# A change to a kernel

A Trainium2 kernel in raw Bass. Each change is traced through the code before it is run; then its result is given, and at the end why.

## The inputs

From the reference program:

~~~python
D_MODEL = 1024
BATCH = 1
SEQ = 128
DEPTH = 1
DEC_BATCH = 1
DEC_SEQ = 1024
PAST_LEN = 256
GRID_W = 64
W_A = 256
W_B = 256
W_C = 512
HEAD_C = 64
H_C = W_C // HEAD_C
D_MIX = W_A + W_B + W_C
CONV_A = 3
CONV_B = 31
LORA_W = 64
LORA_A = 64
N_DIR = 2
OFF_B = 4 * W_A
OFF_C = OFF_B + 3 * W_B
SHIFT_W = 3 * W_C + N_DIR * LORA_W + N_DIR * LORA_A
OFF_G = OFF_C + SHIFT_W
D_IN = OFF_G + W_C
RMS_EPS = 1e-6
LN_EPS = 1e-5
GN_EPS = 64e-5
kernel_name = "hybrid_conv_rwkv7_flow_step"
_drawn_inputs = setup_inputs
def setup_inputs(seed: int = 0) -> dict:
    key = jax.random.key(seed)
    ks = jax.random.split(key, 32)
    nrm = lambda i, shape, s: jax.random.normal(ks[i], shape, jnp.float32) * s
    L = DEPTH
    return {
        'x_prompt': nrm(0, (BATCH, SEQ, D_MODEL), 1.0),
        'x_sample': nrm(1, (DEC_BATCH, DEC_SEQ, D_MODEL), 1.0),
        'c': nrm(2, (DEC_BATCH, D_MODEL), 1.0),
        'state_rwkv': nrm(3, (DEC_BATCH, DEPTH, N_DIR, H_C, HEAD_C, HEAD_C), 0.3),
        'c_ctx': nrm(4, (D_MODEL,), 1.0),
        'ada_w': nrm(5, (L, D_MODEL, 3 * D_MODEL), 0.5 * D_MODEL ** -0.5),
        'ada_b': nrm(6, (L, 3 * D_MODEL), 0.02),
        'g_pre': 1.0 + nrm(7, (L, D_MODEL), 0.05),
        'g_post': 1.0 + nrm(8, (L, D_MODEL), 0.05),
        'w_in': nrm(9, (L, D_MODEL, D_IN), D_MODEL ** -0.5),
        'conv_a': nrm(10, (L, CONV_A, W_A), CONV_A ** -0.5),
        'conv_b': nrm(11, (L, CONV_B, W_B), CONV_B ** -0.5),
        'conv_b_bias': nrm(12, (L, W_B), 0.02),
        'ln_b_g': 1.0 + nrm(13, (L, W_B), 0.05),
        'ln_b_b': nrm(14, (L, W_B), 0.02),
        'mu': jax.random.uniform(ks[15], (L, SHIFT_W), jnp.float32, 0.1, 0.9),
        'w0': jax.random.uniform(ks[16], (L, N_DIR, W_C), jnp.float32, -4.0, 1.0),
        'w2': nrm(17, (L, N_DIR, LORA_W, W_C), 0.1 * LORA_W ** -0.5),
        'a0': nrm(18, (L, N_DIR, W_C), 0.5),
        'a2': nrm(19, (L, N_DIR, LORA_A, W_C), 0.1 * LORA_A ** -0.5),
        'k_k': 0.85 + nrm(20, (L, W_C), 0.05),
        'k_a': 1.0 + nrm(21, (L, W_C), 0.05),
        'r_k': nrm(22, (L, H_C, HEAD_C), 0.1),
        'gn_g': 1.0 + nrm(23, (L, W_C), 0.05),
        'gn_b': nrm(24, (L, W_C), 0.02),
        'w_out': nrm(25, (L, D_MIX, D_MODEL), D_MIX ** -0.5),
    }
def setup_inputs(seed=0):
    import zlib
    import numpy as np
    out = dict(_drawn_inputs(seed))
    spreads = {}
    factors = {'state_rwkv': 7.734,
     'g_post': 3.986,
     'conv_b_bias': 8.0,
     'ln_b_g': 8.0,
     'ln_b_b': 49.869,
     'w2': 4.072,
     'gn_g': 5.306,
     'gn_b': 24.182}
    for name, (base, spread) in spreads.items():
        noise = np.random.default_rng([zlib.crc32(name.encode()), seed]).standard_normal(out[name].shape)
        drawn = base * np.exp(spread * noise) if base else spread * noise
        out[name] = __import__('jax').numpy.asarray(drawn.astype(out[name].dtype))
    for name, factor in factors.items():
        out[name] = (out[name] * factor).astype(out[name].dtype)
    return out
~~~

## The kernel

This version passes the check below. Parts that the changes do not touch are left out, as marked.

~~~python
from contextlib import ExitStack
import concourse.bass as bass
from concourse import mybir
ALU = mybir.AluOpType
ACT = mybir.ActivationFunctionType
F32 = mybir.dt.float32
F32R = mybir.dt.float32r
P = 128
D_MODEL = 1024
KT = D_MODEL // P
SEQ, DEC_SEQ = 128, 1024
GRID_W = 64
ROWS = DEC_SEQ // GRID_W
TP, TS = 2, 132
W = TS + DEC_SEQ + 2
NB = 3
NC = W // NB
# ... lines 18 to 20 left out
C = 64
PAIRS = 4
LEVELS = 6
UNROLL = 4
E_HALF = 0.6065306597126334
RMS_EPS, LN_EPS, GN_EPS, KK_EPS = 1e-6, 1e-5, 64e-5, 1e-12
VEC_ROWS = {}
# ... lines 28 to 31 left out
    VEC_ROWS[_name] = (_n, _rows)
# ... lines 33 to 37 left out
TILES = [kind for kind, _ in PIECES for _ in range(2)]
MIX0 = TILES.index("mix")
MIXES = TILES.count("mix")
RING = 3
# ... lines 42 to 46 left out
HT_BANKS = [(k, TP, P, 0, 0) for k in range(KT)] + \
           [(k, TS + 512 * g, 512, 1 + 4 * g, 1) for g in range(2) for k in range(KT)]
def hybrid_step_kernel(nc, x_prompt, x_sample, c, state_rwkv, c_ctx, ada_w, ada_b, g_pre, g_post, w_in,
# ... lines 50 to 52 left out
    with ctx:
# ... lines 54 to 66 left out
        ps = ctx.enter_context(nc.psum_tensor("ps", [P, 8, 512], F32))
# ... lines 68 to 119 left out
        DIRS = range(2)
# ... lines 121 to 146 left out
        l_kb = [ssem(f"keys_by_token_{d}") for d in DIRS]
# ... lines 148 to 154 left out
        l_Y = [ssem(f"inverse_transposed_ready_{d}") for d in DIRS]
# ... lines 156 to 159 left out
        l_rh = [ssem(f"rhs_copied_{d}") for d in DIRS]
        l_U = [ssem(f"u_multiplied_{d}") for d in DIRS]
        l_uc = [ssem(f"u_copied_{d}") for d in DIRS]
        l_S = [ssem(f"outputs_multiplied_{d}") for d in DIRS]
# ... lines 164 to 177 left out
        hi_of_h = rounded("input_rounded", hT_at, KT, W)
        lo_full = [kkT[:, k, :] if k < 4 else lo2[:, k - 4, :] for k in range(KT)]
        lo_of_h = [kk_r[:, k, :] if k < 4 else lo2_r[:, k - 4, :] for k in range(KT)]
# ... lines 181 to 196 left out
        s_vec = sem1("vectors_landed")
# ... lines 198 to 205 left out
        s_hs = [sem1("hT_rest_by_pool"), sem1("hT_rest_by_dve")]
# ... lines 207 to 226 left out
        s_z = sem1("tile_projected")
# ... lines 228 to 238 left out
        s_cv = sem1("conv_b_done")
# ... lines 240 to 260 left out
        def zbanks(j):
            return ps[:, NB * (j % 2):NB * (j % 2) + NB, 0:NC]
        def as3(a):
            return a.rearrange("p (n w) -> p n w", n=NB)
# ... lines 265 to 270 left out
        with nc.Block() as block:
            @block.sync
            def _(sp):
# ... lines 274 to 279 left out
                for name, (r0, n) in VEC_ROWS.items():
                    sp.dma_start(va[r0:r0 + n, :], flat(given[name]).rearrange("(r p) -> r p", p=P)).then_inc(s_vec, 16)
                sp.dma_start(vb[0:N_CB, :], conv_b.rearrange("a j (h p) -> (a j h) p", p=P)).then_inc(s_vec, 16)
# ... lines 283 to 285 left out
                for n, (kind, k) in enumerate(LOADS):
                    if n >= RING:
                        before, m = LOADS[n - RING]
                        used, per = {"ada": (s_wu, 1), "gate": (s_gu, 1), "z": (s_z, 2)}[before]
# ... lines 290 to 296 left out
                    else:
                        at = 256 * PIECES[k][1]
                        sp.dma_start(slot.rearrange("p (k n) -> p k n", k=KT),
# ... lines 300 to 312 left out
                    if (kind, k) == ("z", MIX0 // 2 + RING):
                        spill(0, ya, s_ya, 2, s_sa)
                    if (kind, k) == ("z", MIX0 // 2 + RING + 1):
# ... lines 316 to 321 left out
            def _(pool):
# ... lines 323 to 344 left out
                for d in range(2):
                    for half in range(2):
                        r = slice(64 * half, 64 * half + 64)
# ... lines 348 to 356 left out
                for a in (0, TS - 2, W - 2):
                    for v, n in ((hi_of_h, KT), (kk_r, 4), (lo2_r, 4)):
                        last = pool.tensor_copy(v[:, :, a:a + 2], kn[:, 0:2 * n].rearrange("p (k c) -> p k c", c=2))
                last.then_inc(s_const, 1)
                for n in range(0, len(HT_BANKS), 2):
                    k, at, w, _, s = HT_BANKS[n]
                    pool.wait_ge(s_hf, n + 1)
                    pool.tensor_tensor(lo_of_h[k][:, at:at + w], lo_full[k][:, at:at + w], hi_of_h[:, k, at:at + w].bitcast(F32),
                                       ALU.subtract).then_inc(s_hs[0], 1)
# ... lines 366 to 370 left out
                for j in range(len(TILES)):
                    if j % 2 == 0 and j // 2 + 1 < len(PIECES):
                        split_rest(j // 2 + 1)
                    m = j - MIX0
                    if m >= 0:
                        if m:
                            pool.wait_ge(s_mix, m)
                        pool.wait_ge(s_raw, m + 1)
                        pool.tensor_tensor(nsum[:, 1:W - 1], raw[:, m % 2, 0:W - 2], raw[:, m % 2, 2:W], ALU.add).then_inc(s_sum, 1)
                pool.wait_ge(s_z, len(TILES))
                pool.memset(hT[:, :, :], 0.0).then_inc(s_zero, 1)
# ... lines 382 to 387 stand in the diff
                act.dma_start(w2s[:, :], w2.rearrange("a n r d -> (a n r) d")).then_inc(s_w2, 16)
                act.dma_start(a2s[:, :], a2.rearrange("a n r d -> (a n r) d")).then_inc(s_w2, 16)
                act.wait_ge(s_vc, 1)
                act.activation(small[:, 18:34], vec[:, 0:16], ACT.Tanh, scale=0.5).then_inc(s_tm, 1)
                for i in range(9):
                    if i in (0, 1, 5):
# ... lines 394 to 400 left out
                for n in range(len(HT_BANKS)):
                    k, at, w, _, s = HT_BANKS[n]
# ... lines 403 to 405 left out
                def round_weights(p):
                    n = LOADS.index(("z", p))
                    act.wait_ge(s_wl[n % RING], 16 * (n // RING + 1))
                    if p >= 2:
                        act.wait_ge(s_z, 2 * (p - 1))
                    act.activation(w_round[:, p % 2, :], ring[:, n % RING, :], ACT.Copy).then_inc(s_wh, 1)
                def kk_norm(a):
                    act.wait_ge(s_mix, 5 + a)
                    act.wait_ge(s_sa, 16)
                    if a:
                        act.wait_ge(s_ks, NB * a)
                    act.activation(zc[:, 17, :], kT[:, a, :], ACT.Square, scale=col("k_k", a)).then_inc(s_kq, 1)
                    r = slice(32 * a, 32 * a + 32)
                    for n in range(NB):
                        act.wait_ge(s_ks, NB * a + n + 1)
                        act.activation(kn[r, n * NC:(n + 1) * NC], ps[r, 6 + n % 2, 0:NC], ACT.Sqrt,
                                       bias=epst[r, 2:3]).then_inc(s_kd, 1)
                def layer_norm():
                    for n in range(NB):
                        cut = slice(n * NC, (n + 1) * NC)
                        act.wait_ge(s_lx, n + 1)
                        act.activation(T[:, 2:4, cut], T[:, 0:2, cut], ACT.Square).then_inc(s_lq, 1)
                        act.wait_ge(s_lv, n + 1)
                        act.activation(raw[:, 0, cut], ps[:, 7, 0:NC], ACT.Sqrt, bias=epst[:, 1:2]).then_inc(s_ls, 1)
                    for g in range(2):
                        act.wait_ge(s_lr, g + 1)
                        act.activation(T[:, 2 + g, :], T[:, g, :], ACT.Tanh, scale=0.5).then_inc(s_lt, 1)
                round_weights(0)
                for j, kind in enumerate(TILES):
# ... lines 435 to 438 left out
                    if kind in ("u2", "gb", "ga", "gc", "xa", "mix"):
                        act.wait_ge(s_z, j + 1)
# ... lines 441 to 457 left out
                        if i >= 2:
                            act.wait_ge(s_sum, i - 1)
                        act.activation(as3(dest(i)), z, ACT.Copy, scale=omu[:, i:i + 1])
                        act.activation(as3(raw[:, i % 2, :]), z, ACT.Copy).then_inc(s_raw, 1)
                    elif kind == "gc":
                        act.activation(as3(T[:, 4 + i, :]), z, ACT.Tanh, scale=0.5).then_inc(s_th, 1)
                    if j == MIX0 - 1:
                        layer_norm()
                    if MIX0 + 5 <= j <= MIX0 + 8:
                        kk_norm(j - MIX0 - 5)
                    if j == MIX0 + 13:
                        act.wait_ge(s_mix, 13)
                        act.activation(lwT, lwT, ACT.Tanh).then_inc(s_lwt, 1)
            @block.tensor
            def _(pe):
                pe.wait_ge(s_const, 1)
                pe.wait_ge(s_vec, 16 * (len(VEC_ROWS) + 1))
                pe.transpose(ps[:, 6, 0:N_VEC], va[0:N_VEC, :], eye[0:N_VEC, 0:N_VEC]).then_inc(s_vt, 1)
                pe.transpose(ps[:, 7, 0:N_CB], vb[0:N_CB, :], eye[0:N_CB, 0:N_CB]).then_inc(s_vt, 1)
                pe.wait_ge(s_smod, 1)
                mods = smod[:, :].rearrange("p (s k) -> p k s", k=KT)
                for k in range(KT):
                    pe.wait_ge(s_wl[k % RING], 16 * (k // RING + 1))
                    for b in range(4):
                        last = pe.matmul(ps[0:2, b, :], mods[:, k, :], ring[:, k % RING, 512 * b:512 * b + 512],
                                         start=(k == 0), stop=(k == KT - 1))
                    last.then_inc(s_wu, 1)
                pe.wait_ge(s_row, 1)
                for m in range(16):
                    last = pe.transpose(ps[:, 4, 2 * m:2 * m + 2], row[:, P * m:P * m + P], eye[0:2, 0:2])
                last.then_inc(s_at, 1)
                pe.wait_ge(s_xn, 9)
                for n, (k, at, w, i0, _) in enumerate(HT_BANKS):
                    if n == 4:
                        pe.wait_ge(s_sc, 1)
                    if n >= 8:
                        pe.wait_ge(s_hf, n - 7)
# ... lines 495 to 508 stand in the diff
                        pe.matmul(ps[:, 7, 0:NC], ones[:, :], T[:, 2, cut], start=True, stop=False)
                        pe.matmul(ps[:, 7, 0:NC], ones[:, :], T[:, 3, cut], start=False, stop=True).then_inc(s_lv, 1)
                def kk_norm(a):
                    pe.wait_ge(s_kq, a + 1)
                    for n in range(NB):
                        if n == 2:
                            pe.wait_ge(s_kd, NB * a + 1)
                        elif a:
                            pe.wait_ge(s_kd, NB * a)
                        pe.matmul(ps[32 * a:32 * a + 32, 6 + n % 2, 0:NC], heads[:, 48:80], zc[:, 17, n * NC:(n + 1) * NC],
# ... lines 519 to 526 stand in the diff
                    w_hi = w_round[:, p % 2, :].rearrange("p (k n) -> p k n", k=KT)
                    w_lo = w_rest[:, LOADS.index(("z", p)) % RING, :].rearrange("p (k n) -> p k n", k=KT)
                    if j % 2 == 0:
                        pe.wait_ge(s_wh, p + 1)
                        pe.wait_ge(s_wo1, p + 1)
                    if j >= 2:
# ... lines 533 to 543 stand in the diff
                            if k % 2 == 0:
                                pe.wait_ge(s_wl[n % RING], 16 * (n // RING + 1))
                            for b in range(2):
                                at = D_MODEL * (k % 2) + 512 * b
                                last = pe.matmul(ps[0:2, 6 + b, :], mods[:, k, :], ring[:, n % RING, at:at + 512],
# ... lines 549 to 558 stand in the diff
                    for n in range(NB):
                        at = NB * a + n
                        if at >= 2:
                            pe.wait_ge(s_kn, at - 1)
                        pe.matmul(ps[:, 6 + at % 2, 0:NC], back[r, :], kn[r, n * NC:(n + 1) * NC],
                                  start=True, stop=True).then_inc(s_kp, 1)
            @block.vector
            def _(dve):
# ... lines 567 to 589 left out
                dve.wait_ge(s_wu, KT)
# ... lines 591 to 594 left out
                dve.tensor_copy(shf[:, :, :], cols4[:, 0:KT, :])
                dve.scalar_tensor_tensor(out=scl[:, :, :], in0=cols4[:, KT:, :], scalar=1.0,
                                         in1=cols("g_pre").unsqueeze(2).to_broadcast([P, KT, 2]),
                                         op0=ALU.add, op1=ALU.mult).then_inc(s_sc, 1)
                dve.wait_ge(s_sc, 1)
                for n in range(len(HT_BANKS)):
                    k, at, w, _, s = HT_BANKS[n]
# ... lines 602 to 604 left out
                    if n % 2:
                        dve.wait_ge(s_hf, n + 1)
                        dve.tensor_tensor(lo_of_h[k][:, at:at + w], lo_full[k][:, at:at + w], hi_of_h[:, k, at:at + w].bitcast(F32),
                                          ALU.subtract).then_inc(s_hs[1], 1)
                def conv_taps(g, first, last):
                    x, o = T[:, 2 + g, :], T[:, 4 + g, :]
                    order = [CONV_B // 2] + [t for t in range(CONV_B) if t != CONV_B // 2]
                    for t in order[first:last]:
# ... lines 613 to 617 left out
                        for at, n, step in ((TP, SEQ, 1), (TS, ROWS, GRID_W)):
# ... lines 619 to 621 left out
                            a, b = at + lo * step, at + hi * step
                            done = dve.scalar_tensor_tensor(out=o[:, a:b], in0=x[:, a + off * step:b + off * step], scalar=w,
                                                            in1=o[:, a:b], op0=ALU.mult, op1=ALU.add)
                        if t == order[-1]:
                            done.then_inc(s_cv, 1)
# ... lines 627 to 639 left out
                def layer_norm():
                    for n in range(NB):
                        cut = slice(n * NC, (n + 1) * NC)
                        dve.wait_ge(s_lm, n + 1)
                        dve.tensor_tensor(T[:, 0:2, cut], T[:, 4:6, cut],
                                          ps[:, 6, 0:NC].unsqueeze(1).to_broadcast([P, 2, NC]), ALU.subtract).then_inc(s_lx, 1)
                        dve.wait_ge(s_ls, n + 1)
                        link(dve.reciprocal(raw[:, 0, cut], raw[:, 0, cut]))
                        link(dve.tensor_tensor(T[:, 0:2, cut], T[:, 0:2, cut],
                                               raw[:, 0, cut].unsqueeze(1).to_broadcast([P, 2, NC]), ALU.mult))
                    for g in range(2):
                        dve.tensor_scalar(T[:, g, :], T[:, g, :], col("ln_b_g", g), col("ln_b_b", g),
                                          ALU.mult, ALU.add).then_inc(s_lr, 1)
                    for g in range(2):
                        dve.wait_ge(s_lt, g + 1)
                        link(dve.scalar_tensor_tensor(out=T[:, 2 + g, :], in0=T[:, 2 + g, :], scalar=1.0, in1=T[:, g, :],
                                                      op0=ALU.add, op1=ALU.mult))
                        dve.scalar_tensor_tensor(out=T[:, 6 + g, :], in0=T[:, 2 + g, :], scalar=0.25, in1=T[:, 6 + g, :],
                                                 op0=ALU.mult, op1=ALU.mult).then_inc(s_yb, 1)
                for j, kind in enumerate(TILES):
                    h, z = j % 2, zbanks(j)
                    i = j - TILES.index(kind)
                    if j == 2 * GATE_AFTER + 1:
                        dve.wait_ge(s_gu, KT // 2)
                        link(dve.tensor_tensor(grow, ps[0:2, 6:8, :].rearrange("p b n -> p (b n)"), grow, ALU.add))
                        dve.tensor_tensor(grow, grow, gpost, ALU.mult).then_inc(s_gr, 1)
                    if kind in ("u1", "gb", "cg", "bg", "ga", "gc"):
                        dve.wait_ge(s_z, j + 1)
# ... lines 668 to 690 left out
                    elif kind == "ga":
# ... lines 692 to 695 left out
                        dve.tensor_tensor(ya[:, h, :], ya[:, h, :], xa[:, 2 + h, :], ALU.mult).then_inc(s_ya, 1)
                        if h:
                            layer_norm()
                    elif kind == "mix":
                        dve.wait_ge(s_sum, i + 1)
# ... lines 701 to 707 stand in the diff
                        dve.wait_ge(s_th, i + 1)
                        dve.scalar_tensor_tensor(out=as3(T[:, 4 + i, :]), in0=as3(T[:, 4 + i, :]), scalar=1.0, in1=z,
                                                 op0=ALU.add, op1=ALU.mult).then_inc(s_gc, 1)
                for at in range(NB * PAIRS):
                    a, cut = at // NB, slice(at % NB * NC, at % NB * NC + NC)
                    dve.wait_ge(s_kp, at + 1)
                    dve.scalar_tensor_tensor(out=kkT[:, a, cut], in0=kT[:, a, cut], scalar=col("k_k", a),
                                             in1=ps[:, 6 + at % 2, 0:NC], op0=ALU.mult, op1=ALU.mult).then_inc(s_kn, 1)
# ... lines 716 to 721 left out
        xw = take(PAIRS, 2, C)
        av = take(PAIRS, 2, C)
        LA = take(PAIRS, 2, C)
        LB = take(PAIRS, 2, C)
        eA, eB, eN = take(PAIRS, 2, C), LB, LA
        kd = take(2, PAIRS, C)
        keep = take(512)
        dend = take(2, 2, PAIRS)
        GL = [take(PAIRS, 3, C) for _ in DIRS]
        GR = [[take(PAIRS, 4, C) for _ in DIRS] for _ in range(2)]
        AB = [[take(PAIRS, C) for _ in DIRS] for _ in range(2)]
        Ub = [take(PAIRS, P) for _ in DIRS]
        Um = [take(PAIRS, P) for _ in DIRS]
        X = [take(PAIRS, P) for _ in DIRS]
        Y = [take(PAIRS, P) for _ in DIRS]
        PX = [take(PAIRS, P) for _ in DIRS]
        KB = [take(PAIRS, 2, C) for _ in DIRS]
        SU = [take(2, PAIRS, 2, C) for _ in DIRS]
        RH = [take(PAIRS, C) for _ in DIRS]
        VD = [xw, av]
        stin = [v.rearrange("p a b c -> p (a b c)") for v in KB]
# ... lines 743 to 750 left out
        with nc.Block() as block:
            @block.vector
            def _(dve):
                for d in DIRS:
                    dve.memset(Ub[d], 0.0)
                    dve.memset(SU[d], 0.0)
# ... lines 757 to 759 left out
                dve.memset(keep.rearrange("p (n c) -> p n c", c=C)[:, :, 0:1], 0.0)
        lo, hi = slice(0, 64), slice(64, 128)
        def pairs(bank, w):
            return ps[:, bank, 0:PAIRS * w].rearrange("p (a b) -> p a b", a=PAIRS)
        def chunk(tiles, col):
            return tiles[:, :, bass.ds(col, C)]
        def steps(solve, prepare, start=0):
# ... lines 767 to 770 left out
            with nc.Block() as block:
                @block.scalar
                def _(act):
                    for t in range(N):
                        so, pr = solve[t], prepare[t]
                        nxt = (start + t + 1) % 2
                        def stage_lora():
                            earlier(act, l_lora, 2 * t)
                            for n, src in enumerate((lwT, laT)):
                                for d in DIRS:
                                    r = slice(64 * d, 64 * d + 64)
                                    act.activation(ls[r, n, r], src[r, bass.ds(pr[d], C)], ACT.Copy).then_inc(l_stage, 1)
                        def v_by_token(d):
                            earlier(act, l_S[d], t)
                            act.wait_ge(l_vt[d], t + 1)
                            vt = ps[:, 6 + d, :].rearrange("p (a h c) -> p a h c", a=PAIRS, h=2)
                            for g, r in ((0, hi), (1, lo)):
                                act.activation(SU[d][r, :, :, g, :],
                                               vt[r, :, g, :].unsqueeze(1).to_broadcast([64, 2, PAIRS, C]),
# ... lines 790 to 797 left out
                        def copy_y(d, l):
                            if l < LEVELS - 1:
                                act.wait_ge(l_X[d], 4 * t + l)
                            else:
                                act.wait_ge(l_Q[d], 5 * t + l)
                            act.activation(Y[d], pairs(2 * d + 1, P), ACT.Copy).then_inc(l_Y[d], 1)
                        def keys_by_token(d):
                            for g in range(2):
                                act.wait_ge(l_kt[d], 2 * t + g + 1)
                                act.activation(KB[d][:, :, g, :], pairs((6, 4)[d] + g, P)[:, :, 64 * g:64 * g + 64],
                                               ACT.Copy).then_inc(l_kb[d], 1)
                        def exps():
# ... lines 810 to 815 left out
                            for d in DIRS:
                                end = C - 1 if d == 0 else 0
                                act.activation(dend[:, nxt, d, :], eA[:, :, d, end], ACT.Copy).then_inc(l_end, 1)
                        def negate_rhs(d):
                            act.wait_ge(l_rhs[d], t + 1)
                            act.activation(RH[d], pairs(6 + d, C), ACT.Copy, scale=-1.0).then_inc(l_rh[d], 1)
                        def double_v(d):
# ... lines 823 to 825 left out
                            act.activation(VD[d], chunk(vT, pr[d]).unsqueeze(2).to_broadcast([P, PAIRS, 2, C]),
                                           ACT.Copy).then_inc(l_vd[d], 1)
                        def copy_u(d):
                            act.wait_ge(l_U[d], t + 1)
                            u = pairs(2 * d, C)
                            for g, r in ((0, lo), (1, hi)):
                                act.activation(SU[d][r, 1, :, g, :], u[r], ACT.Copy).then_inc(l_uc[d], 1)
                        if pr:
                            stage_lora()
                        if so:
# ... lines 836 to 838 left out
                        if so:
                            v_by_token(1)
                            copy_y(0, 1)
                        if pr:
                            sigmoid()
                        if so:
                            copy_y(1, 1)
                            keys_by_token(0)
                            copy_y(0, 2)
                        if pr:
                            exps()
                        if so:
                            copy_y(1, 2)
                            keys_by_token(1)
                            copy_y(0, 3)
                            negate_rhs(0)
                            negate_rhs(1)
                            copy_y(1, 3)
                        if pr:
# ... lines 858 to 867 stand in the diff
                    for t in range(N):
                        so, pr = solve[t], prepare[t]
                        now, nxt = (start + t) % 2, (start + t + 1) % 2
                        def level_product(d, l):
                            if l == 1:
                                earlier(pe, l_um0[d], 2 * t)
                                earlier(pe, l_X0[d], t)
                                earlier(pe, l_uc[d], 2 * t)
# ... lines 876 to 878 left out
                            for a in range(PAIRS):
                                last = pe.matmul(pairs(2 * d, P)[:, a, :], Um[d][:, a, :], X[d][:, a, :], start=True, stop=True)
                            last.then_inc(l_P[d], 1)
                        def level_update(d, l):
# ... lines 883 to 885 left out
                            else:
                                pe.wait_ge(l_Y[d], 5 * t + l - 1)
                            for a in range(PAIRS):
                                last = pe.matmul(pairs(2 * d + 1, P)[:, a, :], PX[d][:, a, :], Y[d][:, a, :], start=True, stop=True)
                            last.then_inc(l_Q[d], 1)
                        def transpose_v():
                            for d in DIRS:
                                earlier(pe, l_vd[d], t)
                                earlier(pe, l_g[1], t)
                                for a in range(PAIRS):
                                    last = pe.transpose(pairs(6 + d, P)[:, a, :], VD[d][:, a].rearrange("p b c -> p (b c)"), eye[:, :])
                                last.then_inc(l_vt[d], 1)
                        def lora():
                            earlier(pe, l_g[0], t)
                            for n, w in enumerate((w2s, a2s)):
                                pe.wait_ge(l_stage, 4 * t + 2 * n + 2)
                                for a in range(PAIRS):
                                    last = pe.matmul(pairs(4 + n, P)[:, a, :], w[:, P * a:P * a + P], ls[:, n, :],
                                                     start=True, stop=True)
                                last.then_inc(l_lora, 1)
                        def transpose_keys(d):
# ... lines 907 to 911 left out
                            for g in range(2):
                                for a in range(PAIRS):
                                    last = pe.transpose(pairs((6, 4)[d] + g, P)[:, a, :],
                                                        GL[d][:, a, g:g + 2, :].rearrange("p b c -> p (b c)"), eye[:, :])
                                last.then_inc(l_kt[d], 1)
                        def rhs():
                            pe.wait_ge(l_kb[0], 2 * t + 2)
                            for d in DIRS:
                                earlier(pe, l_st[d], 2 * t)
                                for a in range(PAIRS):
                                    for g in range(2):
                                        last = pe.matmul(pairs(6 + d, C)[64 * g:64 * g + 64, a, :], GR[now][d][:, a, 3 * g, :],
                                                         SU[d][:, 0, a, g, :], start=True, stop=True)
                                last.then_inc(l_rhs[d], 1)
                        def gram(d):
                            pe.wait_ge(l_ops[d], t + 1)
                            if so and d == 0:
                                pe.wait_ge(l_kb[1], 2 * t + 2)
                            if so and d == 1:
                                pe.wait_ge(l_rh[0], t + 1)
                                pe.wait_ge(l_rh[1], t + 1)
                            for g in range(2):
                                r = slice(64 * g, 64 * g + 64)
                                for a in range(PAIRS):
# ... lines 936 to 941 stand in the diff
                        if pr:
                            lora()
                        if so:
                            level_update(0, 1)
                            level_product(1, 1)
                            level_product(0, 2)
# ... lines 948 to 961 left out
                        if so:
                            level_update(0, 4)
                            level_product(1, 4)
                            level_product(0, 5)
                            level_update(1, 4)
                        if pr:
                            gram(1)
# ... lines 969 to 997 stand in the diff
                    def link(ins):
                        n_pool[0] += 1
                        ins.then_inc(l_pool, 1)
                        pool.wait_ge(l_pool, n_pool[0])
                    def mask_level(d, l):
                        return pool.tensor_tensor(Um[d], Ub[d], lvl[:, l, :].unsqueeze(1).to_broadcast([P, PAIRS, P]), ALU.mult)
                    for t in range(N):
                        so, pr = solve[t], prepare[t]
# ... lines 1006 to 1008 left out
                        def b_keys(d):
                            if so:
# ... lines 1011 to 1018 left out
                        if so:
# ... lines 1020 to 1025 left out
                        if so:
# ... lines 1027 to 1029 left out
                        if pr:
                            bonus_keys(0)
                            bonus_keys(1)
                            for d in DIRS:
                                if so:
# ... lines 1035 to 1041 left out
                def _(dve):
# ... lines 1043 to 1047 left out
                    def wide(name):
                        return cols(name).rearrange("p (d a) -> p a d", d=2).unsqueeze(3).to_broadcast([P, PAIRS, 2, C])
                    def mask(d, r, slots):
                        return tri[r, d, slots, :].unsqueeze(1).to_broadcast([64, PAIRS, slots.stop - slots.start, C])
                    eyes = eye[:, :].unsqueeze(1).to_broadcast([P, PAIRS, P])
                    for t in range(N):
                        so, pr = solve[t], prepare[t]
                        now, nxt = (start + t) % 2, (start + t + 1) % 2
                        def transpose_x(d, l):
                            dve.wait_ge(l_Q[d], 5 * t + l)
                            dve.transpose(X[d], pairs(2 * d + 1, P)).then_inc(l_X[d], 1)
                        def add_bias():
                            for n, (x, bias) in enumerate(((xw, "w0"), (av, "a0"))):
                                dve.wait_ge(l_lora, 2 * t + n + 1)
                                if so:
# ... lines 1063 to 1070 left out
                        def split_decays():
                            dve.tensor_tensor(LB[:, :, 0], LA[:, :, 0], xw[:, :, 0], ALU.subtract)
                            link(dve.tensor_tensor(LB[:, :, 1], LA[:, :, 1, C - 1:C].to_broadcast([P, PAIRS, C]),
# ... lines 1074 to 1086 left out
                        def queries(d):
                            kk2 = chunk(kkT, pr[d]).unsqueeze(2).to_broadcast([P, PAIRS, 2, C])
                            r2 = chunk(rT, pr[d]).unsqueeze(2).to_broadcast([P, PAIRS, 2, C])
                            earlier(dve, l_S[d], t)
                            dve.wait_ge(l_exp, 3 * t + 3)
                            dve.tensor_tensor(GR[nxt][d][:, :, 0:4:3, :], kk2,
                                              eB[:, :, d].unsqueeze(2).to_broadcast([P, PAIRS, 2, C]), ALU.mult)
                            dve.tensor_tensor(GR[nxt][d][:, :, 1:3, :], r2,
                                              eA[:, :, d].unsqueeze(2).to_broadcast([P, PAIRS, 2, C]), ALU.mult)
# ... lines 1096 to 1101 left out
                        def masks(d):
                            ga, gb = (ps[:, 4 + 2 * d + g, :].rearrange("p (a s c) -> p a s c", a=PAIRS, s=2) for g in range(2))
                            if so:
                                dve.wait_ge(l_um[d], 4 * t + 4)
                            dve.wait_ge(l_gram[d], 2 * t + 1)
                            dve.tensor_tensor(Ub[d][lo, :, 0:64], ga[lo, :, 0], mask(d, lo, slice(0, 1))[:, :, 0], ALU.mult).then_inc(l_u[d], 1)
                            dve.wait_ge(l_gram[d], 2 * t + 2)
                            dve.tensor_tensor(Ub[d][hi, :, 64:128], gb[hi, :, 1], mask(d, hi, slice(0, 1))[:, :, 0], ALU.mult).then_inc(l_u[d], 1)
                            dve.tensor_tensor(GR[nxt][d][hi, :, 0:2, :], ga[hi], mask(d, hi, slice(0, 2)), ALU.mult)
                            dve.tensor_tensor(GR[nxt][d][lo, :, 2:4, :], gb[lo], mask(d, lo, slice(1, 3)), ALU.mult)
                            dve.tensor_tensor(AB[nxt][d][lo], ga[lo, :, 1], mask(d, lo, slice(1, 2))[:, :, 0], ALU.mult)
                            dve.tensor_tensor(AB[nxt][d][hi], gb[hi, :, 0], mask(d, hi, slice(1, 2))[:, :, 0], ALU.mult).then_inc(l_g[d], 1)
                        def factor(d, l):
                            dve.wait_ge(l_P[d], 5 * t + l)
                            dve.tensor_tensor(PX[d], eyes, pairs(2 * d, P), ALU.subtract).then_inc(l_pc[d], 1)
                        if so:
# ... lines 1118 to 1120 left out
                        if so:
# ... lines 1122 to 1125 left out
                        if so:
# ... lines 1127 to 1130 left out
                        if so:
# ... lines 1132 to 1135 left out
                        if so:
# ... lines 1137 to 1140 left out
                        if so:
# ... lines 1142 to 1145 left out
                        if so:
# ... lines 1147 to 1150 left out
                        if so:
# ... lines 1152 to 1155 left out
                        if so:
# ... lines 1157 to 1160 left out
                        if so:
                            factor(1, 5)
                        if pr:
                            masks(1)
                            for d in DIRS:
                                dve.wait_ge(l_um0[d], 2 * t + 1)
                                if so:
                                    dve.wait_ge(l_U[d], t + 1)
                                dve.tensor_tensor(Y[d], eyes, Um[d], ALU.subtract).then_inc(l_Y0[d], 1)
                                dve.wait_ge(l_Y0[d], t + 1)
                                dve.transpose(X[d], Y[d]).then_inc(l_X0[d], 1)
                        if so:
                            for d in DIRS:
                                dve.wait_ge(l_S[d], t + 1)
                                yc = chunk(y, so[d])
                                link(dve.tensor_tensor(yc, yc, pairs(2 * d + 1, C), ALU.add))
                                s = ps[:, 2 * d + 1, 256:512].rearrange("p (a c) -> p a c", a=PAIRS)
                                for g, r in ((0, lo), (1, hi)):
                                    dve.tensor_tensor(SU[d][r, 0, :, g, :], SU[d][r, 0, :, g, :], s[r], ALU.add).then_inc(l_sum, 1)
                                dve.wait_ge(l_sum, 4 * t + 2 * d + 2)
                                for g, r in ((0, lo), (1, hi)):
                                    dve.tensor_tensor(SU[d][r, 0, :, g, :], SU[d][r, 0, :, g, :],
                                                      dend[r, now, d, :].unsqueeze(2).to_broadcast([64, PAIRS, C]),
                                                      ALU.mult).then_inc(l_st[d], 1)
            nc.all_engine_barrier(sems_to_clear=range(nums[0], nums[-1] + 1))
        def first_columns(base, chunks, i):
            return base + C * i, base + C * (chunks - 1) - C * i
        PC, SC = SEQ // C, DEC_SEQ // C
# ... lines 1189 to 1193 left out
        with nc.Block() as block:
            @block.sync
            def _(sp):
                sp.wait_ge(s_sz, 1)
                for d in DIRS:
                    for g in range(2):
                        r = slice(64 * g, 64 * g + 64)
                        sp.dma_start(stin[d].rearrange("p (a k) -> p a k", a=PAIRS)[r, :, r], state_in[d, g]).then_inc(s_sl, 16)
                sp.wait_ge(s_sc2, 1)
                for d in DIRS:
                    for g in range(2):
                        r = slice(64 * g, 64 * g + 64)
# ... lines 1206 to 1208 left out
            def _(pe):
                for d in DIRS:
                    for a in range(PAIRS):
                        last = pe.transpose(pairs(d, P)[:, a, :], SU[d][:, 0, a].rearrange("p b c -> p (b c)"), eye[:, :])
                last.then_inc(s_so, 1)
                pe.wait_ge(s_sl, 64)
                for d in DIRS:
                    for a in range(PAIRS):
                        last = pe.transpose(pairs(2 + d, P)[:, a, :], stin[d][:, P * a:P * a + P], eye[:, :])
                last.then_inc(s_st, 1)
            @block.vector
            def _(dve):
# ... lines 1221 to 1223 left out
                dve.tensor_copy(sout[0], pairs(0, P))
                dve.tensor_copy(sout[1], pairs(1, P)).then_inc(s_sc2, 1)
                dve.wait_ge(s_st, 1)
                for d in DIRS:
                    dve.tensor_copy(SU[d][:, 0].rearrange("p a b c -> p a (b c)"), pairs(2 + d, P))
# ... lines 1229 to 1231 left out
        last = [first_columns(TS, SC, n) for n in range(SC - UNROLL, SC)]
# ... lines 1233 to 1245 left out
        BLOCKS = [(a, slice(b * NC, (b + 1) * NC)) for b in range(NB) for a in range(4)]
# ... lines 1247 to 1275 left out
        with nc.Block() as block:
            @block.sync
            def _(sp):
# ... lines 1279 to 1282 left out
                for n, cut in enumerate(GT_PARTS):
                    sp.dma_start(gt[:, :, cut], mix_dram[4:8, :, cut].rearrange("m p w -> p m w")).then_inc(s_gl, 16)
# ... lines 1285 to 1300 left out
            def _(pe):
                def mean_and_bonus(n):
                    a, cut = BLOCKS[n]
# ... lines 1304 to 1307 left out
                    pe.matmul(ps[:, 4, 0:NC], heads[:, :], y[:, a, cut], start=True, stop=True).then_inc(f_pm, 1)
# ... lines 1309 to 1311 left out
                    pe.matmul(ps[:, 5, 0:NC], heads[:, :], q[:, a, cut], start=True, stop=True).then_inc(f_pb, 1)
# ... lines 1313 to 1319 left out
                def spread(n):
# ... lines 1321 to 1329 left out
                    pe.matmul(ps[:, (7, 4)[a % 2], 0:NC], back[r, :], sd[r, :], start=True, stop=True).then_inc(f_pr, 1)
# ... lines 1331 to 1339 left out
                def output(i):
# ... lines 1341 to 1347 left out
                    for k in range(8):
                        src = yab[:, k, at:at + P] if k < 4 else y[:, k - 4, at:at + P]
                        for b in range(2):
                            last = pe.matmul(ps[:, 2 * (i % 2) + b, :], src, wo[:, k, 512 * b:512 * b + 512],
                                             start=(k == 0), stop=(k == 7))
                    last.then_inc(s_o, 1)
# ... lines 1354 to 1364 left out
            def _(act):
                def bonus_keys(a):
                    act.activation(q[:, a, :], q[:, a, :], ACT.Copy, scale=col("r_k", a)).then_inc(f_bq, 1)
                def deviation(b):
# ... lines 1369 to 1371 left out
                    act.activation(sd, ps[:, 6, 0:NC], ACT.Sqrt, bias=epst[:, 3:4], scale=1.0 / HEAD).then_inc(f_sd, 1)
                def affine(n):
                    a, cut = BLOCKS[n]
                    act.wait_ge(f_n, n + 1)
                    act.activation(y[:, a, cut], y[:, a, cut], ACT.Identity, bias=col("gn_b", a), scale=col("gn_g", a)).then_inc(f_af, 1)
# ... lines 1377 to 1383 left out
                def square(n):
                    a, cut = BLOCKS[n]
# ... lines 1386 to 1388 left out
                    act.activation(sq[:, n % 2, :], y[:, a, cut], ACT.Square).then_inc(f_sq, 1)
# ... lines 1390 to 1404 left out
            def _(pool):
                for n, (a, cut) in enumerate(BLOCKS):
                    pool.wait_ge(f_af, n + 1)
                    pool.wait_ge(f_bd, n + 1)
                    pool.tensor_tensor(y[:, a, cut], y[:, a, cut], vT[:, a, cut], ALU.add).then_inc(f_bo, 1)
            @block.vector
            def _(dve):
                def centre(n):
                    a, cut = BLOCKS[n]
# ... lines 1414 to 1417 left out
                    dve.tensor_tensor(vT[:, a, cut], vT[:, a, cut], ps[:, 5, 0:NC], ALU.mult).then_inc(f_bd, 1)
# ... lines 1419 to 1421 left out
                def normalise(n):
                    a, cut = BLOCKS[n]
                    dve.wait_ge(f_pr, n + 1)
                    dve.tensor_tensor(y[:, a, cut], y[:, a, cut], ps[:, (7, 4)[a % 2], 0:NC], ALU.mult).then_inc(f_n, 1)
                def gate(n):
                    a, cut = BLOCKS[n]
# ... lines 1428 to 1474 left out
~~~

## The check

Each version is built for the chip and then run in the instruction-level simulator with its race detector on. The run must end, and the outputs must be finite and agree with the reference within bounds. A version can fail by a data race, a semaphore race, a deadlock, NaN or inf, wrong values, a read of memory that it has not written, or a refusal by the build. The simulator fills memory that was never written with NaN and refuses most reads of bytes that still belong to an earlier tile.

## Change 1, to the kernel above

~~~diff
--- before.py
+++ after.py
@@ -382,6 +382,7 @@
             @block.scalar
             def _(act):
                 xs = x_sample[0].rearrange("(i p) d -> p i d", p=P)
+                act.wait_ge(s_vec, 16 * (len(VEC_ROWS) + 1))
                 act.dma_start(xtok[:, 0, :], x_prompt[0]).then_inc(s_x[0], 16)
                 act.dma_start(xtok[:, 1:5, :], xs[:, 0:4, :]).then_inc(s_x[1], 16)
                 act.dma_start(xtok[:, 5:9, :], xs[:, 4:8, :]).then_inc(s_x[2], 16)
@@ -495,14 +496,19 @@
                     for i in range(w // P):
                         last = pe.transpose(ps[:, n % 8, P * i:P * i + P], xtok[:, i0 + i, P * k:P * k + P], eye[:, :])
                     last.then_inc(s_xt, 1)
-                def layer_norm():
-                    pe.wait_ge(s_cv, 2)
-                    for n in range(NB):
+                def layer_norm(step):
+                    if step < NB:
+                        n = step
                         cut = slice(n * NC, (n + 1) * NC)
-                        if n:
+                        if n == 0:
+                            pe.wait_ge(s_cv, 2)
+                        else:
                             pe.wait_ge(s_lx, n)
                         pe.matmul(ps[:, 6, 0:NC], ones[:, :], T[:, 4, cut], start=True, stop=False)
                         pe.matmul(ps[:, 6, 0:NC], ones[:, :], T[:, 5, cut], start=False, stop=True).then_inc(s_lm, 1)
+                    if step > 0:
+                        n = step - 1
+                        cut = slice(n * NC, (n + 1) * NC)
                         pe.wait_ge(s_lq, n + 1)
                         if n:
                             pe.wait_ge(s_ls, n)
@@ -519,8 +525,6 @@
                                   start=True, stop=True).then_inc(s_ks, 1)
                 pe.wait_ge(s_const, 2)
                 pe.wait_ge(s_w2, 32)
-                for by in range(2):
-                    pe.wait_ge(s_hs[by], len(HT_BANKS) // 2)
                 for j in range(len(TILES)):
                     p = j // 2
                     cut = slice(P * (j % 2), P * (j % 2) + P)
@@ -533,11 +537,19 @@
                         pe.wait_ge(*read_by(j - 2))
                     for b in range(NB):
                         o, cols_b = ps[:, NB * (j % 2) + b, 0:NC], slice(NC * b, NC * (b + 1))
+                        if j == 0 and b < 2:
+                            for by in range(2):
+                                pe.wait_ge(s_hs[by], (KT, len(HT_BANKS) // 2)[b])
                         for k in range(KT):
                             pe.matmul(o, w_hi[:, k, cut], hi_of_h[:, k, cols_b], start=(k == 0), stop=False)
                             pe.matmul(o, w_hi[:, k, cut], lo_of_h[k][:, cols_b], start=False, stop=False)
                             last = pe.matmul(o, w_lo[:, k, cut], hi_of_h[:, k, cols_b], start=False, stop=(k == KT - 1))
-                    last.then_inc(s_z, 1)
+                        if b == NB - 1:
+                            last.then_inc(s_z, 1)
+                        if j == MIX0 or (j == MIX0 + 1 and b == 0):
+                            layer_norm(NB * (j - MIX0) + b)
+                        if MIX0 + 6 <= j <= MIX0 + 9 and b == 0:
+                            kk_norm(j - MIX0 - 6)
                     if j == 2 * GATE_AFTER - 1:
                         for k in range(KT):
                             n = LOADS.index(("gate", k // 2))
@@ -549,10 +561,6 @@
                                                  start=(k == 0), stop=(k == KT - 1))
                             if k % 2:
                                 last.then_inc(s_gu, 1)
-                    if j == MIX0:
-                        layer_norm()
-                    if MIX0 + 5 <= j <= MIX0 + 8:
-                        kk_norm(j - MIX0 - 5)
                 pe.wait_ge(s_kr, 1)
                 for a in range(PAIRS):
                     r = slice(32 * a, 32 * a + 32)
@@ -701,7 +709,7 @@
                         o = dest(i)[:, 1:W - 1]
                         dve.scalar_tensor_tensor(out=o, in0=nsum[:, 1:W - 1], scalar=hmu[:, i:i + 1], in1=o,
                                                  op0=ALU.mult, op1=ALU.add).then_inc(s_mix, 1)
-                        if i == 9:
+                        if i == 11:
                             dve.wait_ge(s_kd, NB * PAIRS)
                             dve.reciprocal(kn, kn).then_inc(s_kr, 1)
                     elif kind == "gc":
@@ -858,10 +866,11 @@
                             double_v(0)
                             double_v(1)
                         if so:
-                            for l in (4, 5):
-                                for d in DIRS:
-                                    copy_y(d, l)
+                            copy_y(0, 4)
+                            copy_y(1, 4)
+                            copy_y(0, 5)
                             copy_u(0)
+                            copy_y(1, 5)
                             copy_u(1)
                 @block.tensor
                 def _(pe):
@@ -936,6 +945,27 @@
                                     last = pe.matmul(pairs(4 + 2 * d + g, P)[:, a, :], GL[d][r, a, g:g + 2, :],
                                                      GR[nxt][d][r, a, 2 * g:2 * g + 2, :], start=True, stop=True)
                                 last.then_inc(l_gram[d], 1)
+                        def solve_u(d):
+                            pe.wait_ge(l_Y[d], 5 * t + 5)
+                            pe.wait_ge(l_rh[d], t + 1)
+                            for a in range(PAIRS):
+                                last = pe.matmul(pairs(2 * d, C)[:, a, :], Y[d][:, a, :], RH[d][:, a, :],
+                                                 start=True, stop=True)
+                            last.then_inc(l_U[d], 1)
+                        def outputs(d):
+                            pe.wait_ge(l_kb[d], 2 * t + 2)
+                            pe.wait_ge(l_uc[d], 2 * t + 2)
+                            for a in range(PAIRS):
+                                for g in range(2):
+                                    r = slice(64 * g, 64 * g + 64)
+                                    o = pairs(2 * d + 1, C)[r, a, :]
+                                    pe.matmul(o, SU[d][:, 0, a, g, :], GR[now][d][:, a, 1 + g, :], start=True, stop=False)
+                                    pe.matmul(o, SU[d][r, 1, a, g, :], AB[now][d][r, a, :], start=False, stop=True)
+                            for a in range(PAIRS):
+                                for g in range(2):
+                                    last = pe.matmul(ps[64 * g:64 * g + 64, 2 * d + 1, 256 + C * a:256 + C * a + C],
+                                                     KB[d][:, a, g, :], SU[d][:, 1, a, g, :], start=True, stop=True)
+                            last.then_inc(l_S[d], 1)
                         if so:
                             level_product(0, 1)
                             transpose_v()
@@ -969,29 +999,11 @@
                         if so:
                             level_update(0, 5)
                             level_product(1, 5)
+                            solve_u(0)
                             level_update(1, 5)
-                        if so:
-                            for d in DIRS:
-                                pe.wait_ge(l_Y[d], 5 * t + 5)
-                                pe.wait_ge(l_rh[d], t + 1)
-                                for a in range(PAIRS):
-                                    last = pe.matmul(pairs(2 * d, C)[:, a, :], Y[d][:, a, :], RH[d][:, a, :],
-                                                     start=True, stop=True)
-                                last.then_inc(l_U[d], 1)
-                            pe.wait_ge(l_kb[1], 2 * t + 2)
-                            for d in DIRS:
-                                pe.wait_ge(l_uc[d], 2 * t + 2)
-                                for a in range(PAIRS):
-                                    for g in range(2):
-                                        r = slice(64 * g, 64 * g + 64)
-                                        o = pairs(2 * d + 1, C)[r, a, :]
-                                        pe.matmul(o, SU[d][:, 0, a, g, :], GR[now][d][:, a, 1 + g, :], start=True, stop=False)
-                                        pe.matmul(o, SU[d][r, 1, a, g, :], AB[now][d][r, a, :], start=False, stop=True)
-                                for a in range(PAIRS):
-                                    for g in range(2):
-                                        last = pe.matmul(ps[64 * g:64 * g + 64, 2 * d + 1, 256 + C * a:256 + C * a + C],
-                                                         KB[d][:, a, g, :], SU[d][:, 1, a, g, :], start=True, stop=True)
-                                last.then_inc(l_S[d], 1)
+                            outputs(0)
+                            solve_u(1)
+                            outputs(1)
                 @block.gpsimd
                 def _(pool):
                     n_pool = [0]
~~~

### Trace

1. The hunks, in order.
   - ACT waits on `s_vec` before the `xtok` loads.
   - PE `layer_norm` becomes `layer_norm(step)`: banks 6 and 7, T planes 2 to 5, `s_cv`, `s_lx`, `s_lm`, `s_lq`, `s_ls`, `s_lv`.
   - The `s_hs` waits before the tile loop are removed.
   - They return inside j = 0 at b = 0 and b = 1. `s_z` moves to b = 2, and `layer_norm` and `kk_norm` are called between banks.
   - The old calls are removed. `kk_norm` starts one tile later.
   - DVE `reciprocal(kn, kn)` moves from i = 9 to i = 11.
   - ACT in the scan: `copy_y(0,4)`, `copy_y(1,4)`, `copy_y(0,5)`, `copy_u(0)`, `copy_y(1,5)`, `copy_u(1)`.
   - PE in the scan: `solve_u(d)` and `outputs(d)` as functions, with a new order and `l_kb[d]` in place of `l_kb[1]`.

2. `s_vec`. SP issues len(VEC_ROWS) loads plus `vb`, 16 each. The ACT threshold is that full total, which PE also waits for, so no partial DMA count is used. The printed SP lines before those loads wait on nothing from ACT; lines 274 to 279 are left out. The `xtok` loads only start later.

3. `s_hs` counts. W = 132 + 1024 + 2 = 1158, so NC = 386. HT_BANKS has 8 prompt entries, 8 for columns 132 to 643 and 8 for 644 to 1155. Even n goes to Pool, odd n to DVE.
   - b = 0 reads columns 0 to 385, so it needs n = 0 to 15: eight evens and eight odds, and the threshold is KT = 8 on both.
   - b = 1 reads 386 to 771, so it needs all 24, and the threshold is 12 on both.
   - Pad columns come under `s_const` 2. Each `lo_of_h` write follows `s_hf` n + 1, so the hi part is covered too.

4. Does the early b = 0 matmul hit a PSUM bank still being read? Transposes n = 16, 17, 18 sit in banks 0, 1, 2, exactly the j = 0 banks, and `s_hs` = 8 covers only n up to 15. That alone would allow a bank conflict. However, before the b loop PE waits `s_wo1` >= 1. Pool's `split_rest(0)` stands after its whole `for n in range(0, len(HT_BANKS), 2)` loop, whose last wait is `s_hf` 23, and the Trainium skill's PSUM page says GpSimdE's queue is strict FIFO, so `s_wo1` = 1 comes after `s_hf` = 23.
   Does `s_hf` cover every reader of a bank? The reading lines (403 to 405, 602 to 604) are left out. The only guard for refilling bank n % 8 is `pe.wait_ge(s_hf, n - 7)`, so `s_hf` is the bank's release by the printed protocol. Count 23 releases n = 16 to 18.
   The remaining DVE and Pool work of the HT loops after `s_hf` 23 is on columns 644 and up and, for n = 23, in bank 7, disjoint from b = 0.

5. `layer_norm` order on PE: step 0 mean0; step 1 mean1, var0; step 2 mean2, var1; step 3 (tile MIX0+1, b = 0) var2.
   - mean1 waits `s_lx` 1, posted by DVE's subtract that reads bank 6 for n = 0. mean2 waits `s_lx` 2. Bank 6 is safe.
   - var0 waits `s_lq` 1. var1 waits `s_lq` 2 and `s_ls` 1; var2 waits `s_lq` 3 and `s_ls` 2. Bank 7 is read by ACT's Sqrt, which posts `s_ls`. It is safe.
   - Cycle test: DVE posts lx 1, then waits ls 1. mean1 needs only lx 1; var0 needs lq 1, from ACT after lx 1; ACT then posts ls 1. DVE goes on with lm 2, posts lx 2, and so on. It closes for n = 1 and 2.

6. PE now waits inside tile MIX0 before that tile's `s_z`. ACT runs its `layer_norm` at the end of j = MIX0-1, DVE at `ga` with h = 1, and neither needs tile MIX0's `s_z` there. var2 now stands behind `pe.wait_ge(*read_by(MIX0-1))`. Could that reader be stuck behind DVE's `layer_norm`? DVE's layer norm consumes conv b and `T[:, 6 + g]`, and `ga` completes `ya`, posting `s_ya` before calling `layer_norm()`. ACT's reading of that tile also stands before its own `layer_norm()`. The body of `read_by` is left out, but the printed consumers of `ga` come first. No cycle follows.

7. `s_z` is attached to the b = 2 result, after all three banks' matmuls and before the helper call. The skill's TensorE page has matmuls completing in program order, so this increment covers b = 0 and 1. Helper variables `n` and `cut` are function-local, so the tile's own `cut` survives. Helpers write banks 6 and 7 while tiles use 0 to 5, so their start flags clear no tile accumulation.

8. `kk_norm` shift. ACT `kk_norm(a)` ends tile MIX0+5+a and blocks on `s_ks`; PE supplies it at MIX0+6+a after b = 0.
   - a = 0: PE tile MIX0+6 needs the readers of MIX0+4. ACT has read that tile; Pool's sum and DVE's mix of it need only `s_raw` 5.
   - Weights p = MIX0/2+3 for tile MIX0+6: Pool's `split_rest` is called at MIX0+4, needing at most `s_raw` 4 from the preceding trip. ACT's `round_weights` call stands in lines left out (435 to 438), at the top of the loop where they precede the block at the end of MIX0+5.
   - a = 2: tile MIX0+8 takes its rest from Pool at MIX0+6, which needs `s_raw` 6, posted before ACT's `kk_norm(0)`.
   - a = 3: tile MIX0+9 is odd, with no new weights. ACT has read MIX0+7 before blocking at MIX0+8.
   - `zc[:, 17]` is rewritten only after `s_ks` NB*a; banks 6 and 7 after `s_kd`, as in the printed branches.

9. Reciprocal at i = 11. SHIFT_W = 1792 gives 14 mix tiles, so i = 11 exists. `s_kd` reaches 12 through PE's MIX0+9, which does not wait on DVE's i = 11. `s_mix` 12 is posted before the wait. PE's `s_kr` wait is after the loop. `kn` is next read by `back` matmuls behind `s_kr`.

10. Scan, deadlock test with t = 0. PE: `level_update(0,5)` needs `l_Y[0]` 4 (`copy_y(0,4)`). `level_product(1,5)` depends on the level 4 transpose and the level 5 mask, not on `copy_y(1,5)` (its waits, 876 to 878, are left out). `solve_u(0)` needs `l_Y[0]` 5, from `copy_y(0,5)`, which waits `l_Q[0]` 5, already issued. ACT's `copy_u(0)` then gets `l_U[0]` 1. `level_update(1,5)` needs `l_Y[1]` 4, posted earlier; it gives `l_Q[1]` 5 to `copy_y(1,5)`. `outputs(0)` needs `l_uc[0]` 2. `solve_u(1)` needs `l_Y[1]` 5; then `copy_u(1)` and `outputs(1)`. For a middle t the numbers are 5t+5 and 2t+2, with the same order. DVE waits `l_U[1]` before reading `l_S[0]`, but PE needs nothing later from DVE to reach `solve_u(1)`.

11. Scan, memory. `solve_u(0)` overwrites bank 0 after DVE's `factor(0,5)`, whose product PX feeds the preceding `level_update(0,5)`. `outputs(0)` overwrites bank 1 after `copy_y(0,5)`, ordered by `l_Y[0]` 5. For d = 1, banks 2 and 3 follow the same chain. DVE rewrites `Y[d]` only after `l_U[d]`. `KB[0]` is guarded by `l_kb[0]` 2t+2, and `KB[1]` by its own count. While ACT writes `SU[1]` in `copy_u(1)`, PE may be finishing `outputs(0)`, which reads `SU[0]` only. `GR[now]` and `AB[now]` come from the previous trip's masks, ahead of DVE's factors in this trip.

12. Weighing. No new operand has a new shape or memory, and no count disagrees. The riskiest access is j = 0, b = 0 writing banks 0 to 2 with `s_hs` only at 8. It is closed by `pe.wait_ge(s_wo1, p + 1)` behind Pool's full HT loop. The tighter tile waits and the scan order form no cycle. The forecast is a pass, with residual doubt in the left-out readers of the HT banks and in `read_by`.

Verdict before the run: it passes the check (chance of passing: 85 in 100).

### Result

The version passed the check.

## Why change 1 passed

A near version deadlocked:

~~~text
DeadlockException: Deadlock detected!
simulate(): machine quiescent with 53 timeline(s) still parked — deadlock:
  core 0 I-141: parked on SemWait { wait: SyncWait { sync_type: semaphore, id: 198, ant_name: Some("tile_projected"), wait_mode: sem_ge_imm, wait_value: Some(26), wait_reg: None }, receive_overhead_ns: 0 }
  core 0 I-2617: parked on SemWait { wait: SyncWait { sync_type: semaphore, id: 219, ant_name: Some("kk_squared"), wait_mode: sem_ge_imm, wait_value: Some(1), wait_reg: None }, receive_overhead_ns: 29 }
~~~

From that version to this one:

~~~diff
--- before.py
+++ after.py
@@ -465,6 +465,6 @@
                     if j == MIX0 - 1:
                         layer_norm()
-                    if MIX0 + 6 <= j <= MIX0 + 9:
-                        kk_norm(j - MIX0 - 6)
+                    if MIX0 + 5 <= j <= MIX0 + 8:
+                        kk_norm(j - MIX0 - 5)
                     if j == MIX0 + 13:
                         act.wait_ge(s_mix, 13)
~~~

The easiest place to break is PE's new `kk_norm(j - MIX0 - 6)` call, placed after b = 0 of tiles MIX0+6 to MIX0+9. Tile j's `last.then_inc(s_z, 1)` comes only at b = 2, and `kk_norm` starts with `pe.wait_ge(s_kq, a + 1)`. So ACT must post `s_kq` without first needing that tile's `s_z`.

ACT's unchanged `if MIX0 + 5 <= j <= MIX0 + 8: kk_norm(j - MIX0 - 5)` does this. It squares for a at the end of tile MIX0+5+a, having waited on `s_z` only up to MIX0+6+a, a count which PE posts before it enters tile MIX0+6+a.

The near version called it on ACT at MIX0+6 to MIX0+9. For a = 0, ACT first needs `act.wait_ge(s_z, j + 1)` = MIX0+7, while PE withholds that post until `s_kq` reaches 1. The message shows "kk_squared" parked at value 1, which fits PE's wait. "tile_projected" is parked at 26. An ACT wait at MIX0+6 would be odd, because MIX0 is even, so 26 is likely another waiter, probably SP's ring reuse; ACT's own line is not shown. The rule comes from the code: an in-order PE stream must not wait for a reader that needs a later increment of the same stream.

On a chip. No chip run of this version is shown, and a pass in the simulator leaves that open.

The trace in hindsight. The forecast was right. Step 8 decided it: it gave ACT's tile MIX0+5+a against PE's MIX0+6+a. It did not state that PE waits `s_kq` before that tile's own `s_z`, the cycle the near version met.

Step 12 is false in "j = 0, b = 0 writing banks 0 to 2": b = 0 writes only bank 0; bank 1 comes after `s_hs` 12, and bank 2 after that. Its choice of riskiest access also missed the `kk_norm` handshake.

Step 7 is false in placing `s_z` "before the helper call": that holds only for `layer_norm(2)`, while every `kk_norm` call and the other `layer_norm` steps run before their tile's `s_z`. Step 11 is false in "PE may be finishing `outputs(0)`": `copy_u(1)` waits for `l_U[1]`, which `solve_u(1)` posts after `outputs(0)` in PE's order, so `outputs(0)` has completed by then; the conclusion that `SU[1]` is safe stands.

Steps 4, 6, 8 and 10 rested partly on left-out lines: the readers of the HT banks, `read_by`, ACT's call of `round_weights`, and the waits of `level_product`. The pass settles those doubts for the simulator's run only.

To carry over. When a helper that waits on another engine moves ahead of a tile's completion increment, check that the other engine posts the awaited semaphore without first waiting for that same increment, and recheck the tile offsets on both engines together.
